# A change to a kernel

A Trainium2 kernel in raw Bass. Each change is traced through the code before it is run; then its result is given, and at the end why.

## The inputs

From the reference program:

~~~python
D_MODEL = 1024
BATCH = 1
SEQ = 256
DEPTH = 1
HEAD_DIM = 64
MIX_WIDTH = D_MODEL
ATT_HEADS = 8
GDN_HEADS = 8
ATT_WIDTH = ATT_HEADS * HEAD_DIM
GDN_WIDTH = GDN_HEADS * HEAD_DIM
MOBA_BLOCK = 256
MOBA_TOPK = 3
MOBA_QCHUNK = 32
GDN_CHUNK = 64
CONV_WIDTH = 4
D_FF = 4 * D_MODEL
REL_BUCKETS = 32
REL_MAX_EXACT = 16
REL_MAX_DIST = 128
EPS = 1e-6
IN_SIZES = [ATT_WIDTH, ATT_WIDTH, ATT_WIDTH, 3 * GDN_WIDTH, GDN_WIDTH, GDN_HEADS, GDN_HEADS]
IN_COLS = sum(IN_SIZES)
CONV_WIDTH_2 = D_MODEL
CONV_K = 3
RET_HEADS = 4
RET_QK_DIM = D_MODEL // RET_HEADS
RET_V_DIM = 2 * RET_QK_DIM
RET_QK = RET_HEADS * RET_QK_DIM
RET_V = RET_HEADS * RET_V_DIM
CHUNK = 128
ROPE_BASE = 10000.0
D_FF_2 = -(-8 * D_MODEL // (3 * 256)) * 256
IN_SIZES_2 = (CONV_WIDTH_2, CONV_WIDTH_2, CONV_WIDTH_2, RET_QK, RET_QK, RET_V, RET_V, D_MODEL, D_MODEL)
N_IN = sum(IN_SIZES_2)
_drawn_inputs = setup_inputs
def setup_inputs(seed=0):
    out = dict(first_inputs(seed))
    for name, value in second_inputs(seed + 1).items():
        if name != "x":
            out[name + "_2"] = value
    return out
def setup_inputs(seed=0):
    import zlib
    import numpy as np
    out = dict(_drawn_inputs(seed))
    spreads = {}
    factors = {'g_ret_2': 6.306, 'g_ffn_2': 3.732}
    for name, (base, spread) in spreads.items():
        noise = np.random.default_rng([zlib.crc32(name.encode()), seed]).standard_normal(out[name].shape)
        drawn = base * np.exp(spread * noise) if base else spread * noise
        out[name] = __import__('jax').numpy.asarray(drawn.astype(out[name].dtype))
    for name, factor in factors.items():
        out[name] = (out[name] * factor).astype(out[name].dtype)
    return out
~~~

## The kernel

This version passes the check below. Parts that the changes do not touch are left out, as marked.

~~~python
import math
from contextlib import ExitStack
import numpy as np
import concourse.bass as bass
from concourse import mybir
F32 = mybir.dt.float32
FR = mybir.dt.float32r
ALU = mybir.AluOpType
ACT = mybir.ActivationFunctionType
AXX = mybir.AxisListType.X
EPS = 1e-6
S = 256
# ... lines 13 to 23 left out
BASE = 8
# ... lines 25 to 30 left out
def table_gdn():
    i = np.arange(128)[:, None]
    j = np.arange(128)[None, :]
    same = i // BASE == j // BASE
    parts = [(i <= j).astype(np.float32), -(i < j).astype(np.float32), np.ones((128, 128), np.float32),
             (same & (i < j)).astype(np.float32), same.astype(np.float32), (i % BASE == j).astype(np.float32),
# ... lines 37 to 40 left out
    half[:, 192:256] = np.tile(same[0:64, 0:64], (2, 1))
# ... lines 42 to 105 left out
for _n, _w in (("pre_mix", 8), ("pre_mlp", 8), ("g_mix", 8), ("g_ffn", 8), ("conv1", 48), ("conv2", 24),
               ("g_ret", 16), ("A_log", 8), ("dt_bias", 8), ("dec_f", 4), ("dec_b", 4), ("gdn_w", 64)):
    SM[_n] = (_at, _w)
    _at += _w
NSM = _at
class Line:
    def __init__(self, sem):
        self.sem, self.at, self.strict = sem, {}, False
    def begin(self, e):
        self.e, self.n, self.met, self.arrivals = e, 0, {}, {}
    def tick(self, *names):
        self.n += 1
        for name in names:
            self.at[name] = self.n
        return 1
    def mark(self, name):
        self.at[name] = self.n
    def wait_ge(self, by, name):
        value = by.at[name] if self.strict else by.at.get(name, 1)
        if value and self.met.get(by, 0) < value:
            self.met[by] = value
            self.e.wait_ge(by.sem, value)
    def wait_dma(self, sem, value=16):
        if self.arrivals.get(sem, 0) < value:
            self.arrivals[sem] = value
            self.e.wait_ge(sem, value)
# ... lines 132 to 138 left out
def rep(a, m):
    return a.unsqueeze(1).broadcast_to([128, m, a.shape[1]])
def cols(c):
    return slice(c * 512, c * 512 + 512)
def heads(a):
    return a.rearrange("p (h n) -> p h n", n=64)
# ... lines 145 to 158 left out
def memory(nc, top):
    M = Memory()
    def sb(stack, name, shape, dt=F32):
        return stack.enter_context(nc.sbuf_tensor("t_" + name, shape, dt))
    M.banks = top.enter_context(nc.psum_tensor("banks", [128, 8, 512], F32))
    M.bank = [M.banks[:, i, :] for i in range(8)]
    M.raw = sb(top, "raw", [128, RR, U])
    M.wh = sb(top, "wh", [128, HR, U], FR)
    M.wl = sb(top, "wl", [128, HR, U], FR)
    M.hx = sb(top, "hx", [128, 8, 2, S], FR)
    M.hh, M.hl = M.hx[:, :, 0, :], M.hx[:, :, 1, :]
    M.x = sb(top, "x", [128, 2, D])
    M.xt = sb(top, "xt", [128, 2, D])
    M.ident = sb(top, "ident", [128, 128])
    M.small = sb(top, "small", [128, 256])
    st = M.st = sb(top, "st", [128, 128])
    M.half = sb(top, "half", [128, 128])
    hold = sb(top, "hold", [128, 2048])
    M.wbc = hold[:, 0:1024]
    M.rest = M.wbc.rearrange("p (i n) -> p i n", i=2)
    M.junk, M.junk2 = hold[:, 1024:1536], hold[:, 1536:2048]
    M.ms, M.mp, M.part, M.xpart = st[:, 0:2], st[:, 2:4], st[:, 4:8], st[:, 8:12]
    M.lg, M.sp = st[:, 16:24], st[:, 24:32]
    M.mv, M.rs = st[:, 40:44].rearrange("p (n w) -> p n w", w=2), st[:, 44:46]
    with ExitStack() as p1:
        cin = M.cin = sb(p1, "cin", [128, 12, S + 3])
        cout = M.cout = sb(p1, "cout", [128, 12, S])
        tm = M.tm = sb(p1, "tm", [128, 2, 1536])
        kb = M.kb = sb(p1, "kb", [128, 2, 512])
        M.dU = sb(p1, "dU", [128, 16, 128])
        M.AT = hold[:].rearrange("p (s n) -> p s n", n=128)
        tab = M.tab = sb(p1, "tab", [128, 10, 128])
        gs = M.gs = sb(p1, "gs", [128, 256])
        cin1 = cin[:].rearrange("p a b -> p (a b)")
        cout1 = cout[:].rearrange("p a s -> p (a s)")
        M.ng8 = kb[:, 0, 0:384]
        M.X = cin1[:, 0:1024].rearrange("p (s n) -> p s n", s=16)
        M.sq = cin1[:, 0:2048]
        M.zz = cin1[:, 2048:3072].rearrange("p (t n) -> p t n", t=2)
        M.nearby = M.xt[:].rearrange("p t (s n) -> p (t s) n", n=128)
        M.XT = M.xt[:, 0, :].rearrange("p (s n) -> p s n", n=64)
        fold = tab[:, 7:10, :].rearrange("p a n -> p (a n)")
        M.levels = [fold[:, 64 * l:64 * l + 64] for l in range(len(LEVELS))]
        M.same64, M.eye64 = fold[:, 192:256], fold[:, 256:320]
# ... lines 203 to 209 stand in the diff
        M.sa1, M.eb1, M.sn = gs[:, 0:16], gs[:, 16:32], gs[:, 32:48]
        M.ea, M.beta, M.graw, M.gcum = gs[:, 48:56], gs[:, 56:72], gs[:, 72:88], gs[:, 88:104]
        M.eg, M.kdx, M.rn, M.so = gs[:, 104:120], gs[:, 120:136], gs[:, 136:168], gs[:, 176:192]
        M.ab_ = M.ng8[:, 0:128].rearrange("p (s i) -> p s i", i=BASE)
        M.xc = M.ng8[:, 128:256].rearrange("p (s i) -> p s i", i=BASE)
        M.pr = M.ng8[:, 256:384].rearrange("p (s i) -> p s i", i=BASE)
        M.co = M.sq[:, 1024:2048]
        M.Ug = [heads(kb[:, g, :]) for g in range(2)]
        M.zt = cout1[:, 0:1024].rearrange("p (c n) -> p c n", c=2)
        M.vn, M.S1 = tm[:, 1, 0:512], tm[:, 1, 512:768]
        M.o_all = M.sq[:, 0:1024].rearrange("p (c n) -> p c n", c=2)
        M.qs, M.r1 = M.sq[:, 1024:1536], M.sq[:, 1536:2048]
        M.osq = kb[:].rearrange("p c n -> p (c n)")
        with ExitStack() as pa:
            M.qT = sb(pa, "qT", [128, 4, S])
            M.kTa = sb(pa, "kTa", [128, 4, S])
            M.va = sb(pa, "va", [128, 2, 512])
            M.P = sb(pa, "P", [128, 2, 384])
            M.PT = sb(pa, "PT", [128, 2, 384])
            M.T = sb(pa, "T", [128, 2, 384])
            M.oh, M.ng = M.PT[0:32, 0, :], M.PT[0:8, 1, :]
            M.rb, M.rrow = M.va[0:32, 0, 0:8], M.va[0:8, 1, 0:384]
            def four(own, other):
                return [own[:, 0, :], own[:, 1, :], other[:, 0:384], other[:, 384:768]]
            M.Ps, M.PTs, M.Ts = four(M.P, cin1[:, 1024:1792]), four(M.PT, cout1[:, 0:768]), four(M.T, M.xt[:, 1, :])
    with ExitStack() as p2:
        M.up = sb(p2, "up", [128, 2, 512])
        M.tail = sb(p2, "tail", [128, 2, 512])
        M.rl = sb(p2, "rl", [128, 2, 512])
        M.sqb = sb(p2, "sqb", [128, 2, 512])
        M.mh = sb(p2, "mh", [128, 6, S], FR)
        M.ml = sb(p2, "ml", [128, 6, S], FR)
    with ExitStack() as p3:
        M.ya = sb(p3, "ya", [128, 2, D])
        M.Dm = sb(p3, "Dm", [128, 4, 512])
        M.vv = sb(p3, "vv", [128, 2, 512])
        with ExitStack() as pc:
# ... lines 247 to 256 left out
        M.gt = sb(p3, "gt", [128, 4, S])
        M.rt = sb(p3, "rt", [128, 2, 512])
        M.ry = sb(p3, "ry", [128, 4, S])
        M.rh = sb(p3, "rh", [128, 4, S], FR)
        M.rlo = sb(p3, "rlo", [128, 4, S], FR)
        M.sg = sb(p3, "sg", [128, 2, 2, 512])
        M.gh = sb(p3, "gh", [128, 8, S], FR)
        M.gl_ = sb(p3, "gl_", [128, 8, S], FR)
        M.bn = sb(p3, "bn", [128, 2, 8])
    with ExitStack() as p4:
        M.gl = sb(p4, "gl", [128, 2, 512])
        M.gsum = sb(p4, "gsum", [128, 2, 512])
        M.usum = sb(p4, "usum", [128, 2, 512])
        M.gtail = sb(p4, "gtail", [128, 2, 512])
        M.utail = sb(p4, "utail", [128, 2, 512])
        M.fh = sb(p4, "fh", [128, 4, S], FR)
        M.fl = sb(p4, "fl", [128, 4, S], FR)
    return M
def build(nc, A, out):
    with ExitStack() as top:
        M = memory(nc, top)
        PE, AC, DV, PO = (Line(top.enter_context(nc.semaphore(n + "_done"))) for n in ("pe", "act", "dve", "pool"))
        raw_in = [top.enter_context(nc.semaphore(f"raw_in{i}")) for i in range(RR)]
        LD = {n: top.enter_context(nc.semaphore("in_" + n)) for n in (
            "x0", "x1", "small", "ident", "tab", "onehot", "neg", "rbT", "scr", "skew", "post_mix", "post_mlp",
            "dist", "rope", "g_final", *(f"T{h}" for h in range(8)))}
        s_out = top.enter_context(nc.semaphore("out_written"))
        at = {}
        H, W = (M.hh, M.hl), (M.wh, M.wl)
        bank, st, gs, tab, ident = M.bank, M.st, M.gs, M.tab, M.ident
        acc = [[0, 1], [2, 3]]
        TAPS = [("tap", a, 3) for a in range(8)]
        def par(name):
            a, w = SM[name]
            return M.small[:, a:a + w]
        def tensor(e):
# ... lines 293 to 304 left out
            def drain(b, by, name):
                free[b] = (by, name)
# ... lines 307 to 312 left out
            def transpose(o, i):
                q.wait_dma(LD["ident"])
                return e.transpose(o, i, ident[:])
            def b_unit(tile, arrived, by, name, kind="B", to=None, mid=None, halved=False):
# ... lines 317 to 328 left out
                for n_, (c, k, n) in enumerate(order):
                    if halved and n_ == 8 * nt:
                        q.wait_ge(DV, ("lo", i, 0))
                    elif halved and n_ == 12 * nt:
# ... lines 333 to 401 left out
            def a_pair(name, act, arrived, ks, outs, hooks={}, ahead=0):
# ... lines 403 to 410 left out
                for t, n_ in order:
# ... lines 412 to 424 left out
                    elif kk == 1 and n == 2 and c == 1:
# ... lines 426 to 455 left out
            def between(g, drains):
# ... lines 457 to 459 left out
                for t in range(2):
# ... lines 461 to 471 left out
                    for k in range(8):
                        q.wait_ge(DV, ("lo", i0 + k // 4))
                        for n, (a, w) in enumerate(((0, 0), (0, 1), (1, 0))):
# ... lines 475 to 480 left out
                            elif n == 2 and k == 7:
# ... lines 482 to 485 left out
            b = take("bias", 0)
            opened(b)
            q.wait_dma(LD["onehot"])
            q.wait_dma(LD["rbT"])
            e.matmul(bank[b][0:8, 0:384], M.rb, M.oh, start=True, stop=True).then_inc(q.sem, q.tick("bias"))
# ... lines 491 to 493 left out
            b_unit("ab", x_in, AC, "ab", "Z", to=1, halved=True)
            def gates():
                b = take("gates")
                opened(b)
                q.wait_ge(AC, "ab")
                transpose(bank[b][:, 0:128], M.ab[:, 0:128])
                transpose(bank[b][:, 128:256], M.ab[:, 128:256]).then_inc(q.sem, q.tick("gates"))
                drain(b, DV, "eb")
            def token_major(w):
                for c in range(2):
                    b = take(("tm", w, c), 2 * w + c if w < 2 else None)
                    opened(b)
                    for a in range(4):
                        q.wait_ge(AC, ("silu", 2 * w + a // 2))
                        m = transpose(bank[b][:, a * 128:a * 128 + 128], M.cout[:, 4 * w + a, c * 128:c * 128 + 128])
                    m.then_inc(q.sem, q.tick(("tm", w, c)))
                    drain(b, AC, ("sq" if w < 2 else "tm", w, c))
            def queries_and_keys():
                token_major(0)
                token_major(1)
            for u in range(6):
                b_unit(("conv", u), x_in, AC, ("cin", u), halved=u == 0,
                       mid=gates if u == 0 else queries_and_keys if u == 5 else None)
                if u == 1:
                    b = take("sums")
                    opened(b)
                    q.wait_dma(LD["tab"])
                    q.wait_ge(DV, "graw")
                    e.matmul(bank[b][:, 0:16], M.triu, M.graw, start=True, stop=True)
                    e.matmul(bank[b][:, 16:32], M.ones, M.graw, start=True, stop=True).then_inc(q.sem, q.tick("sums"))
                    drain(b, DV, "kdx0")
                elif u == 3:
                    for g in range(4):
                        b = take(("decay", g), g)
                        opened(b)
                        for i in range(4):
                            s = 4 * g + i
# ... lines 531 to 537 stand in the diff
                for w, (src, name) in enumerate(((M.tm[:, c, 512:1024], ("nk", c)), (M.kb[:, c, :], ("kb", c)),
                                                 (M.tm[:, c, 0:512], ("nq", c)))):
                    b = take(("kT", c, w))
                    opened(b)
                    q.wait_ge(DV, name)
                    for a in range(4):
                        m = transpose(bank[b][:, a * 128:a * 128 + 128], src[:, a * 128:a * 128 + 128])
                    m.then_inc(q.sem, q.tick(("kT", c, w)))
                    drain(b, AC, ("kT", c, w))
            b_unit(("qk", 1), x_in, AC, ("qk", 1))
            def att_scores(p):
                bs = [take(("S", 2 * p + w)) for w in range(2)]
                q.wait_ge(AC, ("qk", 3))
                for b in bs:
                    opened(b)
                for w, b in enumerate(bs):
                    r = slice(64 * w, 64 * w + 64)
                    e.matmul(bank[b][:, 0:128], M.qT[r, p, 0:128], M.kTa[r, p, 0:128], start=True, stop=True)
                for w, b in enumerate(bs):
                    r = slice(64 * w, 64 * w + 64)
                    e.matmul(bank[b][:, 128:384], M.qT[r, p, 128:256], M.kTa[r, p, :], start=True,
                             stop=True).then_inc(q.sem, q.tick(("S", 2 * p + w)))
                    drain(b, DV, ("P", 2 * p + w))
            def att_turn(p):
                for h in (2 * p, 2 * p + 1):
                    b = take(("Pt", h))
                    opened(b)
                    q.wait_ge(DV, ("Pn", h))
                    for i in range(3):
                        m = transpose(bank[b][:, i * 128:i * 128 + 128], M.Ps[h % 4][:, i * 128:i * 128 + 128])
                    m.then_inc(q.sem, q.tick(("Pt", h)))
                    drain(b, AC, ("PT", h))
            def att_out(p):
                b = take(("PV", p), 3)
                opened(b)
                q.wait_ge(AC, ("PT", 2 * p + 1))
                q.wait_ge(AC, ("va", 1))
# ... lines 575 to 602 left out
            for i in range(2):
                opened(i)
                e.matmul(bank[i][:], M.same, M.sq[:, i * 512:i * 512 + 512], start=True,
# ... lines 606 to 626 left out
            for l in range(len(LEVELS)):
                for g in range(2):
# ... lines 629 to 635 left out
                    drain(b, DV, ("Ug", l, g))
# ... lines 637 to 646 left out
                for g in range(2):
                    b = take(("R", l, g))
                    opened(b)
                    q.wait_ge(DV, ("Ug", l, g))
                    if l:
                        q.wait_ge(AC, ("XT", l, g))
                    for i in range(8):
                        u, x = lambda p: M.Ug[g][p, i, :], lambda p: M.XT[p, 8 * g + i, :]
# ... lines 655 to 694 left out
            def after_state():
# ... lines 696 to 708 left out
                for h in range(8):
                    m = e.matmul(bank[b][:, h * 64:h * 64 + 64], M.dU[:, h, :], M.vn[:, h * 64:h * 64 + 64],
# ... lines 711 to 739 left out
            def last_outputs():
# ... lines 741 to 743 left out
                for h in range(8):
                    m = e.matmul(bank[b][:, h * 64:h * 64 + 64], M.dU[:, 8 + h, :], M.vn[:, h * 64:h * 64 + 64],
# ... lines 746 to 783 left out
            for i in range(4):
                wide_unit(("xc", i), x_mix2, DV, ("gcv", i))
                wide_unit(("gc", i), x_mix2, DV, ("gcs0", i), pair=0)
# ... lines 787 to 939 left out
        def scalar(e):
# ... lines 941 to 966 left out
            def square_of(a, o, name):
                q.wait_ge(q, "junk")
                e.activation(M.junk, a, ACT.Square, scale=1.0 / 32, accum_out=o).then_inc(q.sem, q.tick(name, "junk"))
# ... lines 970 to 976 left out
            def scale_x(g, t):
                q.wait_ge(PO, ("rstd", g, t))
                e.activation(M.xt[:, t, cols(1)], M.x[:, t, cols(1)], ACT.Copy,
                             scale=M.ms[:, t:t + 1]).then_inc(q.sem, q.tick(("xn", g, t, 1)))
            def turn_x(g, w):
                for k in range(8):
                    b = at["turn", g, k // 2]
                    q.wait_dma(LD["small"])
                    q.wait_ge(PE, ("turn", g, k // 2))
                    e.activation(M.hh[:, k, :], bank[b][:, k % 2 * S:k % 2 * S + S], ACT.Copy,
                                 scale=w[:, k:k + 1]).then_inc(q.sem, q.tick(("xh", g, k)))
            def leading_of_x(g, t, k, w):
# ... lines 989 to 992 left out
                e.activation(M.hh[:, k, t * 128:t * 128 + 128], bank[at["turn", g, t, p]][:, c], ACT.Copy,
                             scale=w[:, k:k + 1]).then_inc(q.sem, q.tick(("xh", g, t, k)))
# ... lines 995 to 1019 left out
            e.dma_start(ident[:], A["ident"]).then_inc(LD["ident"], 16)
            e.dma_start(M.small[:, 0:NSM], A["small"]).then_inc(LD["small"], 16)
            for t in range(2):
                q.wait_dma(LD[f"x{t}"])
# ... lines 1024 to 1026 left out
            turn_x("in", par("pre_mix"))
# ... lines 1028 to 1031 left out
            cw = par("conv1").rearrange("p (a k) -> p a k", k=4)
# ... lines 1033 to 1039 left out
                    q.wait_ge(PE, ("tm", w, c))
                    e.copy(M.tm[:, c, w * 512:w * 512 + 512], bank[b][:]).then_inc(q.sem, q.tick(("tm", w, c)))
                    if w < 2:
                        for name in TAPS:
                            q.wait_ge(DV, name)
                        o = (c * 2 + w) * 512
                        e.activation(M.sq[:, o:o + 512], bank[b][:], ACT.Square).then_inc(
                            q.sem, q.tick(("sq", w, c)))
            for u in range(6):
                next_unit()
                if u == 5:
                    token_major(0)
                    token_major(1)
                elif u == 0:
                    q.wait_ge(DV, "sn0")
                    e.activation(M.sn, M.sn, ACT.Exp).then_inc(q.sem, q.tick("sn1"))
                    q.wait_ge(DV, "eb")
                    e.activation(M.eb1, M.eb1, ACT.Exp, scale=-1.0).then_inc(q.sem, q.tick("eb1"))
                    q.wait_dma(LD["small"])
                    e.activation(M.ea, par("A_log"), ACT.Exp).then_inc(q.sem, q.tick("ea"))
                    q.wait_ge(q, "sn1")
                    e.activation(M.sn, M.sn, ACT.Ln, bias=1.0).then_inc(q.sem, q.tick("sn2"))
                q.wait_ge(PE, ("conv", u))
                e.copy(M.cin[:, 2 * u:2 * u + 2, 3:], halves(bank[at["conv", u]][:])).then_inc(
                    q.sem, q.tick(("cin", u)))
                q.wait_ge(q, ("cin", u))
                q.wait_ge(PO, "pad")
                for i in range(2):
                    a = 2 * u + i
                    e.activation(M.cout[:, a, :], M.cin[:, a, 0:S], ACT.Copy,
                                 scale=cw[:, a, 0:1]).then_inc(q.sem, q.tick(("tap", a, 0)))
                if u == 1:
                    q.wait_ge(DV, "gc")
                    e.activation(M.eg, M.gcum, ACT.Exp).then_inc(q.sem, q.tick("eg"))
                    q.wait_ge(DV, "kdx0")
                    e.activation(M.kdx, M.kdx, ACT.Exp).then_inc(q.sem, q.tick("kdx"))
                elif u:
# ... lines 1077 to 1083 stand in the diff
                q.wait_ge(PE, ("qk", u))
                e.activation((M.qT, M.kTa)[u // 2][:, 2 * (u % 2):2 * (u % 2) + 2, :], halves(bank[at["qk", u]][:]),
                             ACT.Copy, scale=(0.125, 1.0)[u // 2]).then_inc(q.sem, q.tick(("qk", u)))
            next_unit()
            token_major(2)
            next_unit()
# ... lines 1090 to 1097 stand in the diff
                    q.wait_ge(PE, ("kT", c, w))
                    e.copy(dst, quarters(bank[at["kT", c, w]][:])).then_inc(q.sem, q.tick(("kT", c, w)))
            qk(1)
            qk(2)
            qk(3)
            def att_exp(h):
                nm, sm = (gs[:, 192 + 4 * (h % 4) + a:194 + 4 * (h % 4) + a] for a in (0, 2))
                q.wait_ge(DV, ("nm", h))
                for i, (lo, hi_) in enumerate(((0, 128), (128, 384))):
                    e.activation(M.Ps[h % 4][:, lo:hi_], M.Ps[h % 4][:, lo:hi_], ACT.Exp, bias=nm[:, i:i + 1],
                                 accum_out=sm[:, i:i + 1]).then_inc(q.sem, q.tick(("exp", h)))
            def att_turn(p):
                for h in (2 * p, 2 * p + 1):
                    q.wait_ge(PE, ("Pt", h))
                    if p >= 2:
                        q.wait_ge(PE, ("PV", p - 2))
                    e.copy(M.PTs[h % 4], bank[at["Pt", h]][:, 0:384]).then_inc(q.sem, q.tick(("PT", h)))
            def att_out(p):
                q.wait_ge(PE, ("PV", p))
                q.wait_ge(PE, "w_in read")
                e.copy(M.hh[:, p, :], bank[3][:, 0:256]).then_inc(q.sem, q.tick(("oh", p)))
            for i in range(2):
                q.wait_ge(PE, ("co", i))
                e.copy(M.co[:, i * 512:i * 512 + 512], bank[i][:]).then_inc(q.sem, q.tick(("co", i)))
            next_unit()
            att_exp(0)
            att_exp(1)
            for c in range(2):
                q.wait_ge(PE, ("va", c))
                e.copy(M.va[:, c, :], bank[at["va", c]][:]).then_inc(q.sem, q.tick(("va", c)))
                if c == 0:
                    next_unit()
            att_turn(0)
            for g in range(2):
                q.wait_ge(PE, ("Xt", g))
                e.copy(M.X[:, 8 * g:8 * g + 8, :], heads(bank[at["Xt", g]][:])).then_inc(q.sem, q.tick(("X", 0, g)))
                att_exp(2 + g)
            att_out(0)
            for l in range(len(LEVELS)):
                if l:
                    for g in range(2):
                        q.wait_ge(PE, ("Xi", l, g))
                        e.copy(M.XT[:, 8 * g:8 * g + 8, :], heads(bank[at["Xi", l, g]][:])).then_inc(
# ... lines 1141 to 1144 left out
                for g in range(2):
                    q.wait_ge(PE, ("R", l, g))
                    e.copy(dst[:, 8 * g:8 * g + 8, :], heads(bank[at["R", l, g]][:])).then_inc(
# ... lines 1148 to 1170 left out
            def gated_norm(c, name):
                q.wait_ge(DV, name)
                e.activation(M.osq[:, c * 512:c * 512 + 512], M.o_all[:, c, :], ACT.Square,
                             scale=0.125).then_inc(q.sem, q.tick(("osq", c)))
# ... lines 1175 to 1188 left out
            between("mlp", par("pre_mlp"), lambda t: ("up", t), M.up)
# ... lines 1190 to 1202 left out
            for i in range(2, 16):
# ... lines 1204 to 1210 left out
                if i == 9:
                    q.wait_ge(DV, "sp0")
                    e.activation(M.sp, M.sp, ACT.Exp).then_inc(q.sem, q.tick("sp1"))
                    q.wait_ge(q, "sp1")
                    e.activation(M.sp, M.sp, ACT.Ln, bias=1.0).then_inc(q.sem, q.tick("sp2"))
            next_unit()
            next_unit()
            between("mix2", par("g_mix"), lambda t: ("vv", 0, t), M.vv)
# ... lines 1219 to 1229 left out
            for i in range(4):
# ... lines 1231 to 1233 left out
                rest(("gc", i), ("gbs", i - 1) if i else None)
# ... lines 1235 to 1239 left out
                e.activation(M.Dm[:, i, :], M.Dm[:, i, :], ACT.Exp).then_inc(q.sem, q.tick(("D", i)))
# ... lines 1241 to 1314 left out
            w = par("g_ffn")
# ... lines 1316 to 1348 left out
            for t in range(2):
# ... lines 1350 to 1352 left out
                e.activation(M.xt[:, t, 0:384], M.xt[:, t, 0:384], ACT.Copy, scale=M.ms[:, t:t + 1]).then_inc(
                    q.sem, q.tick(("out", t)))
            assert done[0] == len(PLAN)
        def vector(e):
# ... lines 1357 to 1359 left out
            def lo(upto):
                while done[0] < min(upto + 1, len(PLAN)):
# ... lines 1362 to 1367 left out
                    e.tensor_tensor(M.wl[:, h, 0:n], M.raw[:, r, 0:n], M.wh[:, h, 0:n].bitcast(F32),
                                    ALU.subtract).then_inc(q.sem, q.tick(("lo", i)))
# ... lines 1370 to 1372 left out
            def lo_half(p, n=U):
# ... lines 1374 to 1378 left out
                e.tensor_tensor(M.wl[:, i % HR, a], M.raw[:, i % RR, a], M.wh[:, i % HR, a].bitcast(F32),
                                ALU.subtract).then_inc(q.sem, q.tick(("lo", i, p), *[("lo", i)] * p))
            def tt(o, a, b, op, *names):
                return e.tensor_tensor(o, a, b, op).then_inc(q.sem, q.tick(*names))
# ... lines 1383 to 1386 left out
            def stt(o, a, s, b, op0, op1, *names):
                return e.scalar_tensor_tensor(out=o, in0=a, scalar=s, in1=b, op0=op0,
                                              op1=op1).then_inc(q.sem, q.tick(*names))
            def norm_x(g, t):
                q.wait_ge(AC, ("xsq", g, t, 1))
                stt(M.ms[:, t:t + 1], M.xpart[:, 2 * t:2 * t + 1], EPS, M.xpart[:, 2 * t + 1:2 * t + 2], ALU.add,
# ... lines 1393 to 1396 left out
            def turn_x(g, w):
                for k in range(8):
                    b = at["turn", g, k // 2]
                    q.wait_dma(LD["small"])
                    q.wait_ge(AC, ("xh", g, k // 2 * 2 + 1))
                    stt(M.hl[:, k, :], bank[b][:, k % 2 * S:k % 2 * S + S], w[:, k:k + 1], M.hh[:, k, :].bitcast(F32),
                        ALU.mult, ALU.subtract, ("xl", g, k))
            def trailing_of_x(g, t, ks, w):
                for k in ks:
                    p, c = place(k)
                    q.wait_ge(AC, ("xh", g, t, k))
                    stt(M.hl[:, k, t * 128:t * 128 + 128], bank[at["turn", g, t, p]][:, c], w[:, k:k + 1],
                        M.hh[:, k, t * 128:t * 128 + 128].bitcast(F32), ALU.mult, ALU.subtract, ("xl", g, t, k))
# ... lines 1410 to 1419 left out
            def mean_square(g, t):
                q.wait_ge(AC, ("psq", g, t, 1))
                stt(M.mp[:, t:t + 1], M.part[:, 2 * t:2 * t + 1], EPS, M.part[:, 2 * t + 1:2 * t + 2],
                    ALU.add, ALU.add, ("mp", g, t))
            def post_half(g, t, c):
                q.wait_ge(PO, ("post", g, t))
                q.wait_ge(q, ("m", g, t, c))
                stt(M.x[:, t, cols(c)], M.xt[:, t, cols(c)], M.mp[:, t:t + 1], M.x[:, t, cols(c)], ALU.mult,
# ... lines 1428 to 1449 left out
            for t in range(2):
                q.wait_dma(LD[f"x{t}"])
# ... lines 1452 to 1461 left out
            turn_x("in", par("pre_mix"))
            lo_half(0)
            lo_half(1)
            q.wait_ge(PE, "bias")
            q.wait_dma(LD["neg"])
            tt(M.rrow, bank[at["bias"]][0:8, 0:384], M.ng, ALU.add, "row")
            next_unit()
            cw = par("conv1").rearrange("p (a k) -> p a k", k=4)
            rq, rk = (M.rn.rearrange("p (c w h) -> p c w h", c=2, w=2)[:, :, w, :] for w in range(2))
            q.wait_ge(PE, "gates")
            pv = halves(bank[at["gates"]][:, 0:256])
            tt(M.sa, pv[:, :, 112:120], rep(par("dt_bias"), 2), ALU.add, "sa")
            e.tensor_copy(M.eb, pv[:, :, 120:128]).then_inc(q.sem, q.tick("eb"))
            q.wait_ge(q, "sa")
            stt(M.sn, M.sa1, -1.0, M.sa1, ALU.mult, ALU.min, "sn0")
            for u in range(6):
                next_unit()
                if u == 0:
                    q.wait_ge(AC, "eb1")
                    ts(M.eb1, M.eb1, 1.0, None, ALU.add, None, "eb2")
                    q.wait_ge(q, "eb2")
                    e.reciprocal(M.beta, M.eb1).then_inc(q.sem, q.tick("beta"))
                    q.wait_ge(AC, "sn2")
                    stt(M.sn, M.sa1, 0.0, M.sn, ALU.max, ALU.add, "sn3")
                    q.wait_ge(q, "sn3")
                    q.wait_ge(AC, "ea")
                    stt(M.graw.rearrange("p (c h) -> p c h", c=2), M.sn.rearrange("p (c h) -> p c h", c=2), -1.0,
                        rep(M.ea, 2), ALU.mult, ALU.mult, "graw")
                elif u == 5:
                    for c in range(2):
                        for w in range(2):
                            q.wait_ge(AC, ("sq", w, c))
                    e.tensor_reduce(M.rn, heads(M.sq), AXX, ALU.add).then_inc(q.sem, q.tick("rn0"))
                    q.wait_ge(q, "rn0")
                    ts(rq, rq, EPS, 64.0, ALU.add, ALU.mult, "rn1")
                    ts(rk, rk, EPS, None, ALU.add, None, "rn1")
                for k in range(1, 4):
                    for i in range(2):
                        a = 2 * u + i
                        q.wait_ge(AC if k == 1 else q, ("tap", a, k - 1))
                        stt(M.cout[:, a, :], M.cin[:, a, k:k + S], cw[:, a, k:k + 1], M.cout[:, a, :], ALU.mult,
                            ALU.add, ("tap", a, k))
                if u == 1:
                    q.wait_ge(PE, "sums")
                    b = at["sums"]
# ... lines 1507 to 1520 stand in the diff
                q.wait_ge(AC, ("tm", 1, c))
                tt(heads(M.tm[:, c, 512:1024]), heads(M.tm[:, c, 512:1024]), bc(rk[:, c, :], 64), ALU.mult, ("nk", c))
                q.wait_ge(q, ("nk", c))
                tt(heads(M.kb[:, c, :]), heads(M.tm[:, c, 512:1024]), bc(M.beta[:, 8 * c:8 * c + 8], 64), ALU.mult,
                   ("kb", c))
# ... lines 1526 to 1532 stand in the diff
            def att_scores(h):
                nm = gs[:, 192 + 4 * (h % 4):194 + 4 * (h % 4)]
                parts = ((0, 128), (128, 384))
                P = M.Ps[h % 4]
                q.wait_ge(PE, ("S", h))
                if h >= 4:
                    q.wait_ge(PE, ("Pt", h - 4))
                q.wait_dma(LD[f"T{h}"], 32)
                tt(P, bank[at["S", h]][:, 0:384], M.Ts[h % 4], ALU.add, ("P", h))
                q.wait_ge(q, ("P", h))
                for i, (l, r) in enumerate(parts):
                    e.tensor_reduce(nm[:, i:i + 1], P[:, l:r], AXX, ALU.max).then_inc(q.sem, q.tick(("nm0", h)))
                q.wait_ge(q, ("nm0", h))
                ts(nm, nm, -1.0, None, ALU.mult, None, ("nm", h))
            def att_norm(h):
                sm = gs[:, 194 + 4 * (h % 4):196 + 4 * (h % 4)]
                q.wait_ge(AC, ("exp", h))
                e.reciprocal(sm, sm).then_inc(q.sem, q.tick(("sm", h)))
                q.wait_ge(q, ("sm", h))
                for i, (l, r) in enumerate(((0, 128), (128, 384))):
                    ts(M.Ps[h % 4][:, l:r], M.Ps[h % 4][:, l:r], sm[:, i:i + 1], None, ALU.mult, None, ("Pn", h))
            def att_out(p):
                q.wait_ge(AC, ("oh", p))
                tt(M.hl[:, p, :], bank[3][:, 0:256], M.hh[:, p, :].bitcast(F32), ALU.subtract, ("ol", p))
            for g in range(8):
                s0 = 8 * (g // 4) + 4 * (g % 4 // 2) + g % 2
                v = bank[at["KQ", g]][:].rearrange("p (i w n) -> p i w n", i=2, w=2)
                a_, du = M.AT[:, s0:s0 + 3:2, :], M.dU[:, s0:s0 + 3:2, :]
                q.wait_ge(PE, ("KQ", g))
                q.wait_ge(q, "dS")
                tt(a_, v[:, :, 0, :], a_, ALU.mult, ("AT", g))
                tt(du, v[:, :, 1, :], du, ALU.mult, ("dq", g))
            next_unit()
            q.wait_ge(q, ("AT", 7))
            tt(M.nearby, M.AT, rep(M.near, 16), ALU.mult, "near")
            q.wait_ge(q, "near")
            blocks = M.nearby.rearrange("p s (b i) -> p s b i", i=BASE)
            for n in (8, 4, 2):
# ... lines 1571 to 1574 left out
            tt(M.sq[:, 0:1024].rearrange("p (n j) -> p n j", j=BASE), bc(M.ng8[:, 0:128], BASE), rep(M.delta, 128),
               ALU.mult, "spread")
            next_unit()
            tt(M.AT, M.AT, rep(ident[:], 16), ALU.add, "A")
# ... lines 1579 to 1585 left out
            e.tensor_copy(M.xc, rep(M.delta, 16)).then_inc(q.sem, q.tick(("xc0", 0)))
# ... lines 1587 to 1602 left out
            for l in range(len(LEVELS)):
                for g in range(2):
                    q.wait_ge(PE, ("U", l, g))
                    tt(M.Ug[g], heads(bank[at["U", l, g]][:]), rep(M.levels[l], 8), ALU.mult, ("Ug", l, g))
# ... lines 1607 to 1624 left out
            for which, dst in enumerate((M.r1, M.qs)):
                for w in range(2):
                    q.wait_ge(PE, ("onto", which, w))
                    tt(heads(dst).rearrange("p (j w) n -> p j w n", w=2)[:, :, w, :],
                       heads(bank[at["onto", which, w]][:, 0:256]), bc(eg1[:, :, w], 64), ALU.mult, ("onto", which, w))
                if which == 0:
                    q.wait_ge(q, ("onto", 0, 1))
                    q.wait_ge(PO, ("vb", 1))
                    tt(M.r1, M.tm[:, 1, 1024:1536], M.r1, ALU.subtract, "r1")
            next_unit()
            def gated_norm(c):
                o, so = M.o_all[:, c, :], M.so[:, c * 8:c * 8 + 8]
                q.wait_ge(AC, ("osq", c))
                e.tensor_reduce(so, heads(M.osq[:, c * 512:c * 512 + 512]), AXX, ALU.add).then_inc(
# ... lines 1639 to 1646 left out
                tt(heads(o), heads(o), bc(so, 64), ALU.mult, ("on", c))
                q.wait_ge(q, ("on", c))
                q.wait_ge(PO, ("zw", 1))
                tt(o, o, M.zz[:, c, :], ALU.mult, ("y", c))
            def turn_y(c):
                ts_ = slice(c * 128, c * 128 + 128)
                q.wait_ge(AC, ("yh", c))
                tt(M.hl[:, 4:8, ts_], quarters(bank[at["ty", c]][:]), M.hh[:, 4:8, ts_].bitcast(F32), ALU.subtract,
# ... lines 1655 to 1666 left out
            between("mlp", par("pre_mlp"), LD["post_mix"])
            q.mark("mlp")
            def square(i):
# ... lines 1670 to 1680 left out
                stt(M.sqb[:, q_, :], M.rl[:, q_, :], 0.0, M.rl[:, q_, :], ALU.max, ALU.mult, ("sqb", i))
# ... lines 1682 to 1685 left out
                tt(M.ml[:, 2 * r:2 * r + 2, :].rearrange("p a s -> p (a s)"), M.sqb[:, q_, :],
                   M.mh[:, 2 * r:2 * r + 2, :].rearrange("p a s -> p (a s)").bitcast(F32), ALU.subtract, ("ml", i))
            dec = M.small[:, SM["dec_f"][0]:SM["dec_f"][0] + 8]
            for i in range(2, 16):
# ... lines 1690 to 1696 left out
                if i == 8:
                    ts(M.lg, dec, -1.0, None, ALU.mult, None, "lg0")
                    q.wait_ge(q, "lg0")
                    stt(M.sp, M.lg, -1.0, M.lg, ALU.mult, ALU.min, "sp0")
                elif i == 10:
                    q.wait_ge(AC, "sp2")
                    stt(M.sp, M.lg, 0.0, M.sp, ALU.max, ALU.add, "sp3")
# ... lines 1704 to 1707 left out
            between("mix2", par("g_mix"), LD["post_mlp"])
# ... lines 1709 to 1711 left out
            cw2 = par("conv2").rearrange("p (a k) -> p a k", k=3)
# ... lines 1713 to 1718 left out
            for i in range(4):
# ... lines 1720 to 1724 left out
                whole(v, ("gc", i), ("gcs0", i))
# ... lines 1726 to 1728 left out
                for k in range(3):
                    for a in range(2):
# ... lines 1731 to 1736 left out
                        else:
                            q.wait_ge(q, ("cv", i, a, k - 1))
                            stt(M.cv[:, s, a, :], M.uc[:, s, a, k:k + S], w[:, k:k + 1], M.cv[:, s, a, :], ALU.mult,
# ... lines 1740 to 1747 left out
                tt(M.yl[:, 2 * i:2 * i + 2, :], M.cv[:, s], M.yh[:, 2 * i:2 * i + 2, :].bitcast(F32), ALU.subtract,
                   ("cyl", i))
                q.wait_ge(q, "lg")
                q.wait_dma(LD["dist"])
                ts(M.Dm[:, i, :], M.dist[:, 0, :], M.lg[:, i:i + 1], None, ALU.mult, None, ("D0", i))
                q.wait_ge(q, ("D0", i))
                stt(M.Dm[:, i, :], M.dist[:, 1, :], M.lg[:, 4 + i:5 + i], M.Dm[:, i, :], ALU.mult, ALU.add, ("D1", i))
            def rotate(h, w):
# ... lines 1756 to 1759 left out
                q.wait_dma(LD["rope"])
# ... lines 1761 to 1764 left out
                tt(halves(M.ra[:, w, 0, :]), v, rep(M.rope[:, 0, :], 2), ALU.mult, ("ra", h, w))
                tt(halves(M.ra[:, w, 1, :]), v, rep(M.rope[:, 1, :], 2), ALU.mult, ("rb", h, w), ("turned", h, w))
            def scores(h):
                q.wait_ge(PE, ("sc", h))
                q.wait_ge(AC, ("D", h))
                stt(M.Dm[:, h, :], bank[at["sc", h]][:], 1.0 / 16, M.Dm[:, h, :], ALU.mult, ALU.mult, ("DP", h))
# ... lines 1771 to 1789 left out
            for h in range(4):
# ... lines 1791 to 1806 left out
                for n in range(2):
# ... lines 1808 to 1810 left out
                    ts(M.rt[:, n, :], bank[at["rv", h, n]][:], M.mv[:, n, 0:1], M.rs[:, n:n + 1], ALU.subtract,
# ... lines 1812 to 1823 left out
                for u in range(2):
# ... lines 1825 to 1831 left out
                    tt(M.rlo[:, 2 * u:2 * u + 2, :], M.ry[:, 2 * u:2 * u + 2, :],
                       M.rh[:, 2 * u:2 * u + 2, :].bitcast(F32), ALU.subtract, ("rlo", h, u))
# ... lines 1834 to 1844 left out
            def turn_merged(cb):
                for p in (2 * cb, 2 * cb + 1):
                    q.wait_ge(AC, ("mgh", p))
                    tt(M.gl_[:, 2 * p:2 * p + 2, :], halves(bank[at["mt", p]][:]),
                       M.gh[:, 2 * p:2 * p + 2, :].bitcast(F32), ALU.subtract, ("mgl", p))
# ... lines 1850 to 1868 left out
            w = par("g_ffn")
# ... lines 1870 to 1881 left out
            for i in range(11):
# ... lines 1883 to 1895 left out
                tt(M.fl[:, 2 * s:2 * s + 2, :].rearrange("p a s -> p (a s)"), M.gl[:, s, :],
                   M.fh[:, 2 * s:2 * s + 2, :].rearrange("p a s -> p (a s)").bitcast(F32), ALU.subtract, ("fl", i))
# ... lines 1898 to 1901 left out
            for t in range(2):
                for c in range(2):
# ... lines 1904 to 1906 left out
                    q.wait_dma(LD["g_final"])
# ... lines 1908 to 1914 left out
        def gpsimd(e):
            q = PO
            q.begin(e)
            def tt(o, a, b, op, *names):
                return e.tensor_tensor(o, a, b, op).then_inc(q.sem, q.tick(*names))
            def root(a, name):
                q.wait_ge(q, "half")
                tt(a, a, M.half[:, 0:a.shape[1]], ALU.pow, name)
            def rstd(g, t):
                q.wait_ge(DV, ("ms", g, t))
                root(M.ms[:, t:t + 1], ("rstd", g, t))
            def load_T(h):
                skew, dst = A["skew"], M.Ts[h % 4]
                q.wait_dma(LD["skew"])
                if h >= 4:
                    q.wait_ge(DV, ("P", h - 4))
                e.dma_start(dst[:, 128:384], bass.AP(skew.tensor, h * 128 * 384 + 127,
                                                     [[383, 128], [1, 256]])).then_inc(LD[f"T{h}"], 16)
                e.dma_start(dst[:, 0:128], bass.AP(skew.tensor, h * 128 * 384 + 255,
                                                   [[383, 128], [1, 128]])).then_inc(LD[f"T{h}"], 16)
            e.memset(M.half[:], -0.5).then_inc(q.sem, q.tick("half"))
            e.memset(M.cin[:, :, 0:3], 0.0).then_inc(q.sem, q.tick("pad"))
            e.dma_start(M.oh, A["onehot"]).then_inc(LD["onehot"], 16)
            e.dma_start(M.ng, A["neg"]).then_inc(LD["neg"], 16)
            e.dma_start(M.rb, A["rbT"]).then_inc(LD["rbT"], 16)
            rstd("in", 0)
            rstd("in", 1)
            e.dma_start(tab[:], A["tab"].rearrange("p (a n) -> p a n", n=128)).then_inc(LD["tab"], 16)
            q.wait_ge(DV, "row")
            e.dma_start(A["scr"], M.rrow).then_inc(LD["scr"], 16)
            q.wait_dma(LD["scr"])
            e.dma_start(A["skew"], bass.AP(A["scr"].tensor, 0, [[384, 8], [0, 128], [1, 384]])).then_inc(LD["skew"], 16)
            load_T(0)
            load_T(1)
            q.wait_ge(DV, "rn1")
            root(M.rn, "rn")
            for c in range(2):
                o = heads(M.tm[:, c, 1024:1536])
# ... lines 1953 to 1969 stand in the diff
            for c in range(2):
                q.wait_ge(DV, ("so1", c))
                root(M.so[:, c * 8:c * 8 + 8], ("so", c))
            def between(g):
                for t in range(2):
                    q.wait_ge(DV, ("mp", g, t))
                    root(M.mp[:, t:t + 1], ("post", g, t))
                    rstd(g, t)
            between("mlp")
            q.wait_ge(DV, "mlp")
            e.dma_start(M.wbc, A["post_mlp"].partition_broadcast(128)).then_inc(LD["post_mlp"], 16)
            between("mix2")
            for by in (PE, AC, DV):
                q.wait_ge(by, "mix2")
            e.dma_start(M.dist, A["dist"].rearrange("p (a n) -> p a n", a=2)).then_inc(LD["dist"], 16)
            e.dma_start(M.rope[:], A["rope"].rearrange("p (a n) -> p a n", a=2)).then_inc(LD["rope"], 16)
            e.memset(M.uc[:], 0.0).then_inc(q.sem, q.tick("uc"))
            for h in range(4):
                for w, dst in enumerate((M.qr, M.kr)):
                    va, vb = halves(M.ra[:, w, 0, :]), halves(M.ra[:, w, 1, :])
                    q.wait_ge(DV, ("rb", h, w))
                    tt(dst[:, 2 * h, :], va[:, 0], vb[:, 1], ALU.subtract, ("rot0", h, w))
                    tt(dst[:, 2 * h + 1, :], va[:, 1], vb[:, 0], ALU.add, ("rot", h, w))
            q.mark("conv done")
            for by in (PE, AC, DV):
                q.wait_ge(by, "conv done")
            gw = par("g_ret")
            for h in range(4):
                for a in range(4):
                    q.wait_ge(AC, ("gts", h, a // 2))
                    e.tensor_scalar(M.gt[:, a, :], M.gt[:, a, :], gw[:, 4 * h + a:4 * h + a + 1], None,
                                    ALU.mult).then_inc(q.sem, q.tick(("gt", h, a)))
                q.wait_ge(DV, ("rs", h))
                root(M.rs, ("rs", h))
            for t in range(2):
                rstd("ffn", t)
            q.mark("ffn")
            for by in (PE, AC, DV):
                q.wait_ge(by, "ffn")
            e.dma_start(M.wbc, A["g_final"].partition_broadcast(128)).then_inc(LD["g_final"], 16)
            for t in range(2):
                rstd("out", t)
        def sync(e):
# ... lines 2013 to 2021 left out
            for t in range(2):
                e.dma_start(M.x[:, t, :], A["x"][t * 128:t * 128 + 128, :]).then_inc(LD[f"x{t}"], 16)
# ... lines 2024 to 2041 left out
def kernel(**inputs):
# ... lines 2043 to 2046 left out
    for i, u in enumerate(PLAN):
# ... lines 2048 to 2050 left out
        elif u[0] == "Z":
            W[i, :, 0:1024] = w[:, u[2]:u[2] + 128].reshape(8, 128, 128).transpose(1, 0, 2).reshape(128, 1024)
            W[i, :, 1024:] = 0
        elif u[0] == "C":
# ... lines 2055 to 2057 left out
    small = np.empty((128, NSM), np.float32)
    def put(name, a):
        small[:, SM[name][0]:SM[name][0] + SM[name][1]] = a
# ... lines 2061 to 2065 left out
    for name, key in (("A_log", "A_log"), ("dt_bias", "dt_bias"), ("dec_f", "dec_f_2"), ("dec_b", "dec_b_2"),
                      ("gdn_w", "gdn_norm_w")):
        put(name, np.broadcast_to(g[key][0], (128, SM[name][1])))
    onehot, neg = table_onehot()
    arrays = {
        "W": W, "x": np.ascontiguousarray(g["x"][0]), "small": small, "ident": np.eye(128, dtype=np.float32),
        "tab": table_gdn(), "onehot": onehot, "neg": neg, "rbT": np.ascontiguousarray(g["rel_bias"].T),
# ... lines 2073 to 2085 left out
~~~

## The check

Each version is built for the chip and then run in the instruction-level simulator with its race detector on. The run must end, and the outputs must be finite and agree with the reference within bounds. A version can fail by a data race, a semaphore race, a deadlock, NaN or inf, wrong values, a read of memory that it has not written, or a refusal by the build. The simulator fills memory that was never written with NaN and refuses most reads of bytes that still belong to an earlier tile.

## Change 1, to the kernel above

~~~diff
--- before.py
+++ after.py
@@ -203,7 +203,7 @@
         M.kT = cout1[:, 0:1024].rearrange("p (j s) -> p j s", j=4)
         M.kq = cout1[:, 1024:3072].rearrange("p (j c w n) -> p j c w n", j=4, c=2, w=2)
         M.kd = tm[:, 0, 0:512]
-        M.triu, M.nstrict, M.ones, M.near, M.same, delta, M.cap = (tab[:, i, :] for i in range(7))
+        M.triu, M.nstrict, M.ones, M.near, M.same, delta, _ = (tab[:, i, :] for i in range(7))
         M.delta = delta[:, 0:BASE]
         M.ab = M.dU[:, 0:2, :].rearrange("p a n -> p (a n)")
         M.sa, M.eb = (gs[:, i:i + 16].rearrange("p (c h) -> p c h", c=2) for i in (0, 16))
@@ -531,7 +531,7 @@
                             m = e.matmul(bank[b][:, i * 128:i * 128 + 128],
                                          M.graw[:, s:s + 1].broadcast_to([128, 128]), M.triu, start=True, stop=True)
                         m.then_inc(q.sem, q.tick(("decay", g)))
-                        drain(b, DV, ("dU", g))
+                        drain(b, AC, ("drop", g))
             c_block("z", x_in, [(AC, ("zz", t)) for t in range(2)], lambda: token_major(2))
             b_unit(("qk", 0), x_in, AC, ("qk", 0))
             for c in range(2):
@@ -1077,7 +1077,18 @@
                     if u == 2:
                         silu_of(0)
                     silu_of(u - 1)
-                    if u == 5:
+                    if u == 3:
+                        q.wait_ge(DV, "gc")
+                        for g in range(4):
+                            b = at["decay", g]
+                            q.wait_ge(PE, ("decay", g))
+                            for i in range(4):
+                                s = 4 * g + i
+                                e.activation(M.dU[:, s, :], bank[b][:, i * 128:i * 128 + 128], ACT.Relu, scale=-1.0,
+                                             bias=M.gcum[:, s:s + 1]).then_inc(q.sem, q.tick(("drop", g)))
+                        q.wait_ge(q, ("drop", 3))
+                        e.activation(M.dU[:], M.dU[:], ACT.Exp, scale=-1.0).then_inc(q.sem, q.tick("dexp"))
+                    elif u == 5:
                         silu_of(5)
             def qk(u):
                 next_unit()
@@ -1090,8 +1101,6 @@
             for c in range(2):
                 q.wait_ge(PE, ("z", c))
                 e.activation(M.zz[:, c, :], bank[at["z", c]][:], ACT.Silu).then_inc(q.sem, q.tick(("zz", c)))
-            q.wait_ge(DV, ("dU", 3))
-            e.activation(M.dU[:], M.dU[:], ACT.Exp).then_inc(q.sem, q.tick("dexp"))
             qk(0)
             for c in range(2):
                 for w, dst in enumerate((M.kT[:, :, c * 128:c * 128 + 128], M.kq[:, :, c, 0, :], M.kq[:, :, c, 1, :])):
@@ -1507,14 +1516,9 @@
                     e.tensor_copy(M.gcum, bank[b][:, 0:16]).then_inc(q.sem, q.tick("gc"))
                     q.wait_ge(q, "gc")
                     tt(M.kdx, bank[b][:, 16:32], M.gcum, ALU.subtract, "kdx0")
-                elif u == 3:
-                    for g in range(4):
-                        b = at["decay", g]
-                        q.wait_ge(PE, ("decay", g))
-                        for i in range(4):
-                            s = 4 * g + i
-                            stt(M.dU[:, s, :], bank[b][:, i * 128:i * 128 + 128], M.gcum[:, s:s + 1], M.cap,
-                                ALU.subtract, ALU.min, ("dU", g))
+                elif u == 4:
+                    q.wait_ge(AC, "dexp")
+                    tt(M.dU[:], M.dU[:], rep(M.triu, 16), ALU.mult, "dU")
             next_unit()
             q.wait_ge(PO, "rn")
             for c in range(2):
@@ -1526,7 +1530,7 @@
             next_unit()
             for c in range(2):
                 tt(heads(M.tm[:, c, 0:512]), heads(M.tm[:, c, 0:512]), bc(rq[:, c, :], 64), ALU.mult, ("nq", c))
-            q.wait_ge(AC, "dexp")
+            q.wait_ge(q, "dU")
             tt(M.AT, M.dU[:], rep(M.nstrict, 16), ALU.mult, "dS")
             next_unit()
             next_unit()
@@ -1953,17 +1957,18 @@
                 q.wait_ge(AC, ("tm", 2, c))
                 q.wait_ge(DV, "beta")
                 tt(o, o, bc(M.beta[:, 8 * c:8 * c + 8], 64), ALU.mult, ("vb", c))
-            for c in range(2):
-                z = heads(M.zz[:, c, :])
-                q.wait_ge(AC, ("zz", c))
-                q.wait_dma(LD["small"])
-                tt(z, z, rep(par("gdn_w"), 8), ALU.mult, ("zw", c))
             q.wait_ge(AC, ("kT", 1, 2))
             q.wait_ge(AC, "kdx")
             tt(heads(M.kd), heads(M.tm[:, 0, 512:1024]), bc(M.kdx[:, 0:8], 64), ALU.mult, "kd")
             q.wait_ge(DV, "ab_")
             for h in range(2, 8):
                 load_T(h)
+            q.wait_ge(DV, ("Ug", 2, 1))
+            for c in range(2):
+                z = heads(M.zz[:, c, :])
+                q.wait_ge(AC, ("zz", c))
+                q.wait_dma(LD["small"])
+                tt(z, z, rep(par("gdn_w"), 8), ALU.mult, ("zw", c))
             for by in (PE, AC, DV):
                 q.wait_ge(by, "attention")
             e.dma_start(M.wbc, A["post_mix"].partition_broadcast(128)).then_inc(LD["post_mix"], 16)
~~~

### Trace

**1. Hunks in order.**
- `memory`: `M.cap` becomes `_`; tab plane 6 is no longer named.
- Tensor: the decay banks 0..3 are released by `(AC, ("drop", g))` instead of `(DV, ("dU", g))`.
- Scalar, u == 3: 16 Relu activations from banks 0..3 into `M.dU`, then one Exp with scale -1, tick "dexp".
- Scalar, after zz: the wait on `("dU", 3)` and the old Exp are removed.
- Vector: the u == 3 block is removed; u == 4 multiplies `M.dU` by `M.triu`, tick "dU".
- Vector: before "dS", the wait on AC "dexp" becomes a wait on its own "dU".
- Gpsimd: the two `("zw", c)` products move behind "kd" and `load_T(2..7)`, with a new wait on `(DV, ("Ug", 2, 1))`.

**2. Values.** The decay matmul has lhsT `graw[:, s]` broadcast and rhs `triu` (i <= j), so bank[m, n] = gcum_n in every row m. Old: exp(min(gcum_n - gcum_m, cap)). New: Relu(-gcum_n + gcum_m), then exp of its negative. `graw` is -(sn)(ea) with a softplus and an exponential, so it is not positive and gcum falls. For m <= n the Relu argument is >= 0 and exp gives exp(gcum_n - gcum_m). For m > n the Relu gives 0, exp gives 1, and `triu` makes it 0. Could anything overflow? The exponent is never above 0, so values stay in [0, 1]. The entries of `cap` are in a line left out; the triangular result is what decay needs, since `dS` takes `-(i < j)` and `dq` needs i <= j.

**3. Operands on ScalarE.** `scale=-1.0, bias=M.gcum[:, s:s + 1]`: a [128,1] SBUF bias and an fp32 PSUM input, which match out = func(scale*in + bias) in the Trainium skill's ScalarE page. The output is [128,128] fp32 in SBUF. For g = 0, i = 0: s = 0, bank columns 0:128; for g = 3, i = 3: s = 15, columns 384:512. All 16 planes of `dU` are written before the Exp reads `M.dU[:]`.

**4. ScalarE dependencies at u == 3.** `gcum` is written by DV with tick "gc" at DV's u == 1, and `q.wait_ge(DV, "gc")` is present. Bank contents: `q.wait_ge(PE, ("decay", g))`, ticked on the fourth matmul of each bank. Relu to Exp on the same engine: `q.wait_ge(q, ("drop", 3))`, whose name holds the tick of the last of 16 Relus. Is every earlier Relu covered by that count? The ACT queue is strict FIFO per the Trainium skill's PSUM page, and the semaphore has to reach the whole count, to which each Relu adds one. That closes it.

**5. Old occupant of `dU`.** `M.ab = M.dU[:, 0:2, :]` is transposed by PE in "gates" at u == 0. The Relu into planes 0 and 1 comes after `("decay", 0)`, a later PE tick than "gates"; matmuls complete in program order. PE itself had waited on AC "ab". The overwrite is ordered.

**6. Bank release.** `drain(b, AC, ("drop", g))` names the tick of the fourth Relu of that bank (the last `tick` overwrites). Next use of banks 0..3: `take(("tm", w, c), 2 * w + c ...)` in the mid of conv 5, followed by `opened(b)`. The body of `opened` is left out; it serves every other bank from the `free[b]` that `drain` sets. DV no longer reads these banks, so two engines cannot meet there. While ScalarE reads bank 0, PE may write bank 1; those are different banks.

**7. Can u == 3 deadlock?** ScalarE, after `("conv", 3)`, taps 6 and 7, and `silu_of(2)`, waits for decay 0..3. PE issues these directly after conv 3, needing graw, triu and freed banks, nothing later from ScalarE on the printed lines. `silu_of(2)` needs DV's taps of u == 2, whose input ScalarE has already supplied. DV at u == 4 first waits for tap 0 of u = 4, which ScalarE ticks after "dexp"; the later wait on "dexp" is then already satisfied. ScalarE's `silu_of(4)` at u == 5 needs taps that stand before DV's mask product. No cycle appears.

**8. The mask on DV.** `tt(M.dU[:], M.dU[:], rep(M.triu, 16), ...)`: shapes [128,16,128] on each side, both inputs starting at partition 0, so the skill's quadrant hazard does not arise. Who brings in `triu`? The "tab" DMA; DV has no direct wait on it, but at u == 1 it waits on PE "sums", and PE waited on `LD["tab"]` first. Ordered.

**9. What the lost waits carried.**
- DV's "dexp" wait used to stand behind zz. The next DV statement writes `M.AT`, all of `hold`, including `junk`, where ScalarE squared x at the start. The new "dexp" at u == 3 is still later than those squares, so DV is ordered after them.
- `q.wait_ge(q, "dU")` orders the mask before "dS". The later `du` product waits on "dS".
- ScalarE's lost wait on `("dU", 3)`: `silu_of(5)` waits for DV taps of u == 5, which follow. Nothing after it needed more, and zz over the `cin` rows 7..11 still comes after those taps.
- DV's lost wait on decay is carried by "dexp".

**10. Gpsimd.** `M.zz` is `cin1[:, 2048:3072]`. Printed neighbours: `sq` 0:2048, `X` 0:1024, `Ps` spare 1024:1792, `co` inside `sq`; none overlaps, so a later in-place product meets no new tenant. `kd` keeps its waits on `("kT", 1, 2)` and "kdx"; ScalarE's kT comes after its zz, so losing the zz wait loses no order.

**11. Does the new wait have a target, and can it stall?** `("Ug", l, g)` is ticked for l in `range(len(LEVELS))`. `M.levels` takes 64-wide slots below `same64` at 192, which leaves room for three, so l = 2 fits; LEVELS itself is left out. Does DV need Gpsimd before Ug(2, 1)? T2..T7 are issued before this wait, and `load_T(7)` waits only on `("P", 3)`. "vb", "kd" and "rn" also stand before it. The printed reader of `("zw", 1)` is `gated_norm`, after the Ug loop. Gpsimd next waits for "attention" anyway, so the wait blocks nothing earlier.

**12. Names.** Printed uses of `M.cap` and `("dU", g)` are both gone; "dU" as a plain string has one ticker and one waiter. Omitted lines cannot be checked for `M.cap`.

**13. Weighing.** No fault is found. The riskiest access is ScalarE's Relu into `dU` over the old `ab` and out of the decay banks; `q.wait_ge(PE, ("decay", g))` closes it, with `drain(b, AC, ("drop", g))` for the banks. Remaining doubt lies with LEVELS and `opened`. The forecast is that the version passes.

Verdict before the run: it passes the check (chance of passing: 90 in 100).

### Result

The version passed the check.

## Why change 1 passed

A near version failed with a data race:

~~~text
RaceCondition: Single-core race (core 0)
READ(t_dU) without proper synchronization with prior op WRITE(t_dU) which is DVE instruction #84, but this READ is only synchronized with DVE instructions through #83.
Prior Instruction I-1718 : DVE TensorTensor wait:S[dve_done]>=83 out=[dt.float32@t_dU_set:[[2048, 128], [1, 2048]]] in=[dt.float32@t_dU_set:[[2048, 128], [1, 2048]], dt.float32@t_tab_set:[[1280, 128], [0, 16], [1, 128]]] op=AluOpType.mult  update:S[dve_done]++1
[cut]
~~~

From that version to this one:

~~~diff
--- before.py
+++ after.py
@@ -1087,4 +1087,6 @@
                                 e.activation(M.dU[:, s, :], bank[b][:, i * 128:i * 128 + 128], ACT.Relu, scale=-1.0,
                                              bias=M.gcum[:, s:s + 1]).then_inc(q.sem, q.tick(("drop", g)))
+                        q.wait_ge(q, ("drop", 3))
+                        e.activation(M.dU[:], M.dU[:], ACT.Exp, scale=-1.0).then_inc(q.sem, q.tick("dexp"))
                     elif u == 5:
                         silu_of(5)
@@ -1100,5 +1102,4 @@
                 q.wait_ge(PE, ("z", c))
                 e.activation(M.zz[:, c, :], bank[at["z", c]][:], ACT.Silu).then_inc(q.sem, q.tick(("zz", c)))
-            e.activation(M.dU[:], M.dU[:], ACT.Exp, scale=-1.0).then_inc(q.sem, q.tick("dexp"))
             qk(0)
             for c in range(2):
@@ -1516,4 +1517,7 @@
                     q.wait_ge(q, "gc")
                     tt(M.kdx, bank[b][:, 16:32], M.gcum, ALU.subtract, "kdx0")
+                elif u == 4:
+                    q.wait_ge(AC, "dexp")
+                    tt(M.dU[:], M.dU[:], rep(M.triu, 16), ALU.mult, "dU")
             next_unit()
             q.wait_ge(PO, "rn")
@@ -1527,8 +1531,6 @@
             for c in range(2):
                 tt(heads(M.tm[:, c, 0:512]), heads(M.tm[:, c, 0:512]), bc(rq[:, c, :], 64), ALU.mult, ("nq", c))
-            q.wait_ge(AC, "dexp")
+            q.wait_ge(q, "dU")
             tt(M.AT, M.dU[:], rep(M.nstrict, 16), ALU.mult, "dS")
-            q.wait_ge(q, "dS")
-            tt(M.dU[:], M.dU[:], rep(M.triu, 16), ALU.mult, "dU")
             next_unit()
             next_unit()
~~~

The easiest place to break is the causal mask on `M.dU`. The later product `tt(du, v[:, :, 1, :], du, ALU.mult, ("dq", g))` reads `M.dU` after `q.wait_ge(PE, ("KQ", g))` and `q.wait_ge(q, "dS")`; of DV's own ticks it waits there only for "dS". Here the mask is ticked "dU" at u == 4, and `q.wait_ge(q, "dU")` stands before "dS". A wait on "dS" therefore covers the mask.

The near version issued "dS" first, then `q.wait_ge(q, "dS")` and the mask. The message fits: I-1718 waits for `dve_done` >= 83, multiplies `t_dU` by `t_tab` in place, and is #84. So #83 is "dS". The failing reader is synchronized through #83 only. It is cut from the message; likely it is the first `du` product, whose printed waits reach "dS" and no further.

The rule comes from the message: a read must be synchronized with the writing engine's instructions through the write it depends on, here #84; a later tick of that engine, as "dS" is in this version, covers it too. The Trainium skill's VectorE page says the same of one engine: its drain does not make a read-after-write safe. What the near version would return on a chip was not run.

The trace in hindsight. The forecast was right. Step 9 decided it: "`q.wait_ge(q, "dU")` orders the mask before "dS". The later `du` product waits on "dS"." Step 13 nevertheless ranked the Relu into the old `ab` as riskiest; the near run failed at the mask instead.

Step 6 is false as worded: "DV no longer reads these banks". DV does read bank 3 later, in `tt(M.hl[:, p, :], bank[3][:, 0:256], ...)`; only its decay reads are gone.

Steps 6, 7, 9 and 11 rested partly on left-out lines: `opened`, `silu_of` and LEVELS. The pass settles the first two for the simulator: the banks are released in order and nothing deadlocks. It does not by itself show that the wait on `("Ug", 2, 1)` has a target: while `strict` is False, `by.at.get(name, 1)` gives a missing name the value 1, and the lines that set `strict` are left out.

To carry over. When an in-place pass over a buffer is added beside an existing tick, check that every later reader, even on the same engine, waits for that pass's own tick or for a tick ordered after it (on the same engine an explicit drain between them serves too).
